# A change to a kernel

A Trainium2 kernel in Tile. Each change is traced through the code before it is run; then its result is given, and at the end why.

## The inputs

From the reference program:

~~~python
D_MODEL = 1024
BATCH = 1
SEQ = 256
DEPTH = 1
CTX_LEN = 256
GRID_W = 64
H_A = 4
DK_A = 128
DV_A = 128
C_A = H_A * DV_A
SHORT_CONV = 5
CHUNK = 64
H_B = 8
N_B = 64
C_B = H_B * N_B
LORA_W = 64
LORA_A = 64
LORA_G = 128
A_COLS = 4 * C_A + 4 * H_A
B_COLS = 3 * C_B + 2 * LORA_W + 2 * LORA_A + LORA_G
IN_COLS = A_COLS + B_COLS + 2 * D_MODEL
N_GROUPS = 4
EXPERTS_PER_GROUP = 8
N_EXPERTS = N_GROUPS * EXPERTS_PER_GROUP
TOP_K = 2
D_EXPERT = 256
NORM_EPS = 1e-6
LNX_EPS = 1e-5 * N_B
kernel_name = 'hybrid_gdn_rwkv7_hmoe_dit_block'
~~~

The reference program's inputs, by name, type and shape:

~~~text
x: float32 [1, 256, 1024]
c: float32 [1, 1024]
ctx: float32 [1, 256, 1024]
c_ctx: float32 [1024]
ada_w: float32 [1, 1024, 6144]
ada_b: float32 [1, 6144]
norm_mix_g: float32 [1, 1024]
norm_ffn_g: float32 [1, 1024]
w_in: float32 [1, 1024, 6032]
gdn_conv: float32 [1, 5, 1536]
gdn_a_log: float32 [1, 2, 4]
gdn_dt_bias: float32 [1, 2, 4]
gdn_onorm_g: float32 [1, 128]
rwkv_mu: float32 [1, 1920]
rwkv_w0: float32 [1, 2, 512]
rwkv_w2: float32 [1, 2, 64, 512]
rwkv_a0: float32 [1, 2, 512]
rwkv_a2: float32 [1, 2, 64, 512]
rwkv_g2: float32 [1, 128, 512]
rwkv_k_k: float32 [1, 512]
rwkv_k_a: float32 [1, 512]
rwkv_r_k: float32 [1, 8, 64]
rwkv_lnx_g: float32 [1, 512]
rwkv_lnx_b: float32 [1, 512]
w_o_a: float32 [1, 512, 1024]
w_o_b: float32 [1, 512, 1024]
w_out: float32 [1, 1024, 1024]
router_grp: float32 [1, 1024, 4]
router_grp_b: float32 [1, 4]
router_exp: float32 [1, 1024, 32]
router_exp_b: float32 [1, 32]
moe_w_gate: float32 [1, 4, 8, 1024, 256]
moe_w_up: float32 [1, 4, 8, 1024, 256]
moe_w_down: float32 [1, 4, 8, 256, 1024]
final_norm_g: float32 [1024]
~~~

## The kernel

This version passes the check below. Parts that the changes do not touch are left out, as marked.

~~~python
import math
from contextlib import ExitStack
import numpy as np
import concourse.bass as bass
import concourse.tile as tile
from concourse import mybir
F32 = mybir.dt.float32
F32R = mybir.dt.float32r
AF = mybir.ActivationFunctionType
ALU = mybir.AluOpType
AX = mybir.AxisListType
PSUM = bass.MemoryType.PSUM
DRAM = bass.MemoryType.DRAM
P = 128
D = 1024
KD = 8
L = 256
W0 = 64
R0 = 4
C = 64
NH = 4
HB = 8
NE = 32
F = 256
CAP = 32
LIM = CAP
EC = math.exp(-0.5)
EPS = 1e-6
LNEPS = 1e-5 * 64
PAR = {}
_off = 0
for _n, _w in (("g1", 8), ("adab", 16), ("mu", 15), ("w0", 8), ("a0", 8), ("kk", 4), ("ka", 4), ("rk", 4),
               ("lg", 4), ("lb", 4), ("conv", 60), ("og", 1), ("alog", 1), ("dtb", 1), ("am", 1), ("bm", 1)):
    PAR[_n] = (_off, _w)
    _off += _w
NPAR = _off
CST = {}
# ... lines 38 to 44 stand in the diff
def constants():
    c = np.zeros((P, NCST), np.float32)
    def put(n, a):
        o, w = CST[n]
        a = np.asarray(a, np.float32)
        c[:a.shape[0], o:o + w] = a.reshape(a.shape[0], w)
    p = np.arange(P)
    put("ident", np.eye(P))
    put("bd", (p[:, None] // 64 == p[None] // 64))
    put("ones", np.ones((P, P)))
    j = p[:, None] % 64
    i = np.arange(64)[None]
    strict = (j < i) * 1.0
    incl = (j <= i) * 1.0
    put("mka", -strict)
    put("mks", strict)
    put("nms", np.where(j < i, 0.0, -1e30))
    put("nmi", np.where(j <= i, 0.0, -1e30))
    half = p // 64
    mr = np.zeros((P, 2, 2, 64))
    for d in range(2):
        mr[:, d] = (np.where(half == d, -1.0, 1.0)[:, None] * incl)[:, None]
    put("mkr", mr)
    put("rst", np.broadcast_to((np.arange(512) % 64 != 0) * 1.0, (P, 512)))
    sc = np.zeros((64, 8))
    dg = np.zeros((64, 8, 8))
    for d in range(2):
        for h in range(NH):
            sc[32 * d + h, h] = 1
            sc[32 * d + 4 + h, 4 + h] = 1
            dg[32 * d + h, d * NH + h, :] = 1
    put("selc", sc)
    put("dgd", dg)
    put("sgn", np.stack([np.where(half == 0, -1, 1), np.where(half == 0, 1, -1)], 1))
# ... lines 79 to 84 stand in the diff
    def __init__(self, ctx, tc, A, dbg=None):
        self.nw = NB["w"]
        self.ctx, self.tc, self.nc, self.A, self.dbg = ctx, tc, tc.nc, A, dbg or {}
    def mm(self, out, lhsT, rhs, start=True, stop=True):
        return self.nc.tensor.matmul(out, lhsT, rhs, start=start, stop=stop)
    def tr(self, out, in_):
        self.nc.tensor.transpose(out, in_, self.cst("ident"))
    def tt(self, out, a, b, op=ALU.mult, eng=None):
        (eng or self.nc.vector).tensor_tensor(out=out, in0=a, in1=b, op=op)
    def ts(self, out, a, s1, op0, s2=None, op1=None, eng=None):
        kw = {} if op1 is None else {"op1": op1}
        (eng or self.nc.vector).tensor_scalar(out=out, in0=a, scalar1=s1, scalar2=s2, op0=op0, **kw)
    def stt(self, out, a, s, b, op0, op1, eng=None):
        (eng or self.nc.vector).scalar_tensor_tensor(out=out, in0=a, scalar=s, in1=b, op0=op0, op1=op1)
    def act(self, out, in_, func=AF.Copy, **kw):
        return self.nc.scalar.activation(out=out, in_=in_, func=func, **kw)
    def copy(self, out, in_, which):
        return self.act(out, in_) if which % 2 else self.nc.vector.tensor_copy(out, in_)
    def move(self, out, in_, eng):
        if eng == "A":
            self.act(out, in_)
        else:
            (self.nc.vector if eng == "V" else self.nc.gpsimd).tensor_copy(out, in_)
# ... lines 108 to 110 left out
    def cst(self, n, rows=P):
        o, w = CST[n]
        return self.cs[0:rows, o:o + w]
    def par(self, n, i=0, rows=P):
        o, w = PAR[n]
        return self.pr[0:rows, o + i:o + i + 1]
    def parw(self, n, rows=P):
        o, w = PAR[n]
        return self.pr[0:rows, o:o + w]
    @staticmethod
    def t(pool, name, *dims, tag=None, bufs=1, w=None, rows=P, dt=F32):
        n = int(np.prod(dims))
        t = pool.tile([rows, w or n], dt, tag=tag or name, bufs=bufs, name=name)[:, 0:n]
        if len(dims) > 1:
            names = "abcdef"[:len(dims)]
            t = t.rearrange(f"p ({' '.join(names)}) -> p {' '.join(names)}", **dict(zip(names, dims)))
        return t
    def e(self, name, *dims, rows=P):
        return self.t(self.pe, name, *dims, tag="e", bufs=NB["e"], w=520, rows=rows)
    def rt(self, name, *dims):
        return self.t(self.prt, name, *dims, tag="rt", bufs=NB["rt"], w=520)
    def psum(self, tag, name="ps"):
        b, w = PSB[tag]
        return (self.ps2 if tag in ("sc", "ch") else self.ps).tile([P, w], F32, tag=tag, bufs=b, name=name)
    def alt(self, *tags, name="ps"):
        self.turn = getattr(self, "turn", 0) + 1
        return self.psum(tags[self.turn % len(tags)], name)
    def rsq(self, out, ps, n, eps_i=0):
        self.act(out, ps, AF.Ln, scale=1.0 / n, bias=self.eps[0:out.shape[0], eps_i:eps_i + 1])
        self.act(out, out, AF.Exp, scale=-0.5)
    def setup(self):
        nc, A, ctx, tc = self.nc, self.A, self.ctx, self.tc
        self.cp = ctx.enter_context(tc.tile_pool(name="const", bufs=1))
        self.dp = ctx.enter_context(tc.tile_pool(name="dscr", bufs=1, space=DRAM))
        self.psx, self.psy = ExitStack(), ExitStack()
        self.ps = self.psx.enter_context(tc.tile_pool(name="ps", bufs=1, space=PSUM))
        self.ps2 = self.psy.enter_context(tc.tile_pool(name="ps2", bufs=1, space=PSUM, side="right"))
        self.cs = self.cp.tile([P, NCST], F32, name="cs")
        self.pr = self.cp.tile([P, NPAR], F32, name="pr")
        nc.scalar.dma_start(self.pr, A["par"])
        nc.scalar.dma_start(self.cs, A["cst"])
        self.eps = self.cp.tile([P, 2], F32, name="eps")
        for i, v in enumerate((EPS, LNEPS)):
            nc.gpsimd.memset(self.eps[:, i:i + 1], v)
        self.mhalf = self.cp.tile([P, 1], F32, name="mhalf")
# ... lines 156 to 167 stand in the diff
        nc.scalar.dma_start(raw, self.A["cT"])
        self.sc = self.cp.tile([P, KD, 32], F32, name="silc")
        nc.gpsimd.memset(self.sc, 0.0)
        self.act(sg, raw, AF.Tanh, scale=0.5)
        self.ts(raw, raw, 0.5, ALU.mult)
        self.stt(self.sc[:, :, 0:2], sg, 1.0, raw, ALU.add, ALU.mult)
        self.mod = self.cp.tile([P, 2, 2, 8], F32, name="mod")
    def spread(self, out, row, x, rows=slice(0, 64)):
        for i in range(2):
            self.mm(out, self.idr[rows, row:row + 1].to_broadcast([rows.stop - rows.start, out.shape[0]]), x[i][rows],
                    start=i == 0, stop=i == 1)
    def both(self, out, sel, h):
        for i in range(2):
# ... lines 181 to 192 stand in the diff
        for r in range(2):
            self.tt(m[:, :, r], pv[:, :, r], par("adab", 2), ALU.add)
            self.stt(m[:, 1, r], m[:, 1, r], 1.0, par("g1", 1)[:, 0], ALU.add, ALU.mult)
    def ada_rest(self, i, tags):
        b, q = divmod(i, 4)
# ... lines 198 to 204 stand in the diff
            self.tt(self.arow[b], self.arow[b], ps, ALU.add)
    def ada_rows(self, b):
        if b == 0:
            self.ascr = self.dp.tile([8, 512], F32, name="adascr")
        br = self.e("abr", 512)
        self.nc.gpsimd.memset(br, 0.0)
        for g in range(4):
            c0 = 2 * D + b * 2048 + g * 512
            self.nc.sync.dma_start(br[32 * g:32 * g + 1, :], self.A["ada_b"][:, c0:c0 + 512])
        self.tt(br, br, self.arow[b], ALU.add)
        for g in range(4):
            self.nc.sync.dma_start(self.ascr[4 * b + g:4 * b + g + 1, :], br[32 * g:32 * g + 1, :])
        self.adascr = self.ascr.rearrange("r n -> (r n)").unsqueeze(0)
    def split(self, hi, lo, x, eng=None):
        self.act(hi, x)
        self.tt(lo, x, hi.bitcast(F32), ALU.subtract, eng=eng or self.nc.gpsimd)
    def make_u(self, raw, pool):
        nc, A = self.nc, self.A
        self.u = self.t(pool, "u", KD, 2, L, tag="c8")
        xr = [self.t(raw, f"xr{i}", KD, L) for i in range(2)]
        xv = A["xT"].rearrange("(k p) n -> p k n", p=P)
        pss = [self.psum("gc", name="ssq") for _ in range(2)]
        for k in range(0, KD, 2):
            for s in range(2):
                x = xr[s][:, k:k + 2, :]
                nc.scalar.dma_start(x, xv[:, k:k + 2, s * L:(s + 1) * L])
                sq = self.e("sq", 2, L)
                self.tt(sq, x, x, eng=nc.gpsimd if s else None)
                for i in range(2):
                    self.mm(pss[s][:, 0:L], self.cst("ones"), sq[:, i, :], start=(k + i == 0),
                            stop=(k + i == KD - 1))
        rs = self.e("rsu", 2, L)
        for s in range(2):
            self.act(rs[:, s, :], pss[s][:, 0:L], AF.Ln, scale=1.0 / D, bias=self.eps[:, 0:1])
        self.act(rs, rs, AF.Exp, scale=-0.5)
        for k in range(KD):
            if k % 4 == 0:
                self.ada_first(k // 4, raw)
            for s in range(2):
                x = xr[s][:, k, :]
                sh, sc = (self.mod[:, i, 1 - s, k:k + 1] for i in range(2))
                self.stt(x, x, sc, rs[:, s, :], ALU.mult, ALU.mult)
                self.act(self.u[:, k, s, :], x, AF.Identity, bias=sh)
    def prefetch(self, ins, name):
        self.lastld = ins.ins
        self.npre += NB["pf"][name]
# ... lines 251 to 253 left out
    def more(self, n, after=None):
# ... lines 255 to 261 left out
    def piece(self, n, i, q, c=0, m=None, cs=None):
        e = 4 * q + i
        src = self.A[n][e].rearrange("p k c -> p (k c)")
        if (n, e) not in self.ew:
            self.ew[n, e] = self.ep[n, e % NSLOT[n]].tile([P, src.shape[1]], F32, tag=f"{n}{e % NSLOT[n]}", name=n)
        w, s = self.ew[n, e], slice(512 * c, 512 * (c + m) if m else None)
        if cs:
            w, src, s = w.rearrange("p (k c) -> p k c", c=D)[:, :, cs], self.A[n][e][:, :, cs], slice(None)
        return self.nc.sync.dma_start(w[:, s], src[:, s]).ins
    def wraw(self):
        return self.t(self.pw, "w", 512, bufs=self.nw)
    def whalf(self, src, pre=None):
        x = self.wraw()
# ... lines 275 to 278 left out
    def proj(self, m, both, tags=("pj",)):
        src = self.A["w_in"][m].rearrange("p k c -> p (k c)")
        ps = self.first.pop(m, None)
        ws = [self.whalf(src[:, i * 512:(i + 1) * 512]) for i in range(0 if ps is None else 1, 2)]
        if ps is None:
            ps = self.alt(*tags, name="pj")
        for i in range(2 - len(ws), 2):
            self.proj_mm(ps, ws[i - 2 + len(ws)], both, range(4 * i, 4 * i + 4))
        return ps
    EARLY = ("pj", "gc", "gc")
    def proj_first(self, m, tag):
        ps = self.psum(tag, "pj")
        self.proj_mm(ps, self.whalf(self.A["w_in"][m].rearrange("p k c -> p (k c)")[:, 0:512]), True, range(4))
        self.first[m] = ps
    def proj_mm(self, ps, w, both, ks):
        o = ps if both else ps[:, L:512]
        for k in ks:
            u = self.u[:, k].rearrange("p s n -> p (s n)") if both else self.u[:, k, 1]
            self.mm(o, w[:, k % 4 * P:(k % 4 + 1) * P], u, start=k == 0, stop=k == KD - 1)
    def shift_cols(self, ps, i, outs):
# ... lines 299 to 302 left out
        tm, s = self.e("shtm", 2, L), self.e("shs", 2, L)
        s0 = 0 if outs[0] is not None else 1
        if s0 == 0:
            self.act(xp[:, 0, 1:257], ps[:, 0:L])
            self.ts(tm[:, 0, :], ps[:, 0:L], self.omu[:, i:i + 1], ALU.mult)
        lv = ps[:, L:512].rearrange("p (r c) -> p c r", r=R0)
        self.act(xp[:, 1, 1:257].rearrange("p (c r) -> p c r", r=R0), lv)
        self.ts(tm[:, 1, :].rearrange("p (c r) -> p c r", r=R0), lv, self.omu[:, i:i + 1], ALU.mult)
        self.tt(s[:, s0:, :], xp[:, s0:, 0:256], xp[:, s0:, 2:258], ALU.add, eng=nc.gpsimd)
        for seg in range(s0, 2):
            self.stt(outs[seg], s[:, seg, :], self.hmu[:, i:i + 1], tm[:, seg, :], ALU.mult, ALU.add)
    def rwkv_lo(self, pool):
# ... lines 315 to 329 left out
        self.w2, self.a2 = self.t(pool, "w2", 512), self.t(pool, "a2", 512)
        nc.sync.dma_start(self.w2, self.A["w2"])
        nc.sync.dma_start(self.a2, self.A["a2"])
# ... lines 333 to 336 left out
    def rwkv_cols(self, pool, n, p, B):
        m0, i = {"k": (20, 4), "v": (24, 8), "r": (16, 0)}[n]
        for seg in range(n == "r", 2):
            B[n, seg] = self.t(pool, f"B{n}{seg}", 2, L, bufs=NB["kvr"])
# ... lines 341 to 344 left out
    def rwkv_v(self, seg, p, Bv, pool):
        vh = self.t(pool, "vh", 4, 2, 2, C, bufs=NB["vh"])
        for slot, d in ((0, 1), (1, 0)):
            self.act(vh[:, :, :, slot, :], self.dv(Bv, d).rearrange("p j (c n) -> p c j n", n=C))
        self.rput(seg, vh.rearrange("p c j a n -> p c (j a n)"), 1024 + 256 * p)
    def rwkv_g(self):
        g = self.cp.tile([P, L], F32, name="bg")
        self.shift_cols(self.proj(30, False, self.EARLY), 14, (None, g))
        self.act(g, g, AF.Tanh, scale=0.5)
# ... lines 354 to 366 left out
    def rwkv_prep(self, seg, p, B, ab, pool):
        nc = self.nc
        ch = lambda x: x.rearrange("p j (c n) -> p c j n", n=C)
# ... lines 370 to 372 left out
        kk, sq = self.rt("kk", 2, L), self.rt("kksq", 2, L)
        self.tt(kk, Bk, self.parw("kk")[:, 2 * p:2 * p + 2].unsqueeze(2).to_broadcast([P, 2, L]), eng=nc.gpsimd)
        self.tt(sq, kk, kk, eng=nc.gpsimd)
        ps = self.alt("pp", "ch", "ch", name="kkn")
        self.mm(ps, self.cst("bd"), f(sq))
        self.rsq(f(sq), ps, 1.0)
        self.tt(kk, kk, sq)
        kh = sq
        self.act(kh, kk, scale=0.5)
        kds, bks, acs = [], [], []
        for d in range(2):
            lw, ic = self.rt("lw", 2, L), self.rt("ic", 2, L)
            for wi, (wt, src, dst) in enumerate(((self.w2, self.Bw, lw), (self.a2, self.Ba, ic))):
                ps = self.alt("pp", "ch", "ch", name="lo")
                for jj in range(2):
# ... lines 388 to 391 left out
                    self.act(o, ps[:, jj * L:(jj + 1) * L], AF.Tanh, scale=0.5,
                             bias=self.hwa[:, wi * 8 + d * 4 + j:wi * 8 + d * 4 + j + 1])
            self.ts(f(lw), f(lw), 0.5, ALU.mult, 0.5, ALU.add)
            cum, ep = self.rt("cum", 2, L), self.rt("ep", 2, 4, C + 1)
            nc.vector.tensor_tensor_scan(out=f(cum), data0=self.cst("rst"), data1=f(lw), initial=0.0,
                                         op0=ALU.mult, op1=ALU.add)
            nc.gpsimd.memset(ep[:, :, :, 0:1], 1.0)
            self.act(ep[:, :, :, 1:C + 1], cum.rearrange("p j (c n) -> p j c n", n=C), AF.Exp, scale=-EC)
            em = ch(cum)
            self.act(f(cum), f(cum), AF.Exp, scale=EC)
# ... lines 402 to 409 left out
            bk = self.t(pool, "bk", 4, 2, 2, C, bufs=NB["bk"])
            self.tt(bk[:, :, :, 1 - d, :], ch(kd), em)
            self.tt(bk[:, :, :, d, :], ch(ic), em)
            self.rput(seg, x4(bk), 512 * d + 256 * p)
            n = 2 if seg else 1
            a = self.t(pool, "ar", 4, 2, n, C, bufs=NB["ar"], w=1024)
            self.tt(a[:, :, :, 0, :], ch(self.dv(kk, d)), ep[:, :, :, 0:C], eng=nc.gpsimd)
            if seg:
                self.tt(a[:, :, :, 1, :], ch(self.dv(B["r", 1], d)), ep[:, :, :, 1:C + 1], eng=nc.gpsimd)
            self.rput(seg, x4(a), 1536 + n * (256 * d + 128 * p))
            kds.append(kd), bks.append(bk), acs.append(a)
        if seg:
            b = kds[0]
            self.tt(b, b, kds[1][:, :, ::-1], ALU.add, eng=nc.gpsimd)
            self.tt(b, b, B["r", 1], eng=nc.gpsimd)
            self.tt(b, b, self.parw("rk")[:, 2 * p:2 * p + 2].unsqueeze(2).to_broadcast([P, 2, L]), eng=nc.gpsimd)
            ps = self.alt("pp", "ch", "ch", name="bps")
            self.mm(ps, self.cst("bd"), f(b))
            self.tt(b, ps.rearrange("p (j n) -> p j n", j=2), B["v", 1])
            nc.sync.dma_start(self.bonscr[:, 2 * p:2 * p + 2, :], b)
        abv = ab.rearrange("p (s j e) n -> p e s j n", s=4, j=4, e=2)
        m = self.cst("mka").unsqueeze(1).to_broadcast([P, 8, C])
        ps = self.psum("sc", name="abps")
        pv = ps.rearrange("p (e s j n) -> p e s j n", e=2, s=4, j=2)
        for e in range(2):
            r = slice(64 * e, 64 * e + 64)
            for s in range(4):
                for j in range(2):
                    for d in range(2):
                        self.mm(pv[64 * d:64 * d + 64, e, s, j, :], bks[d][r, s, j, d, :], acs[d][r, s, j, 0, :])
        for e in range(2):
            for s in range(4):
# ... lines 442 to 480 stand in the diff
            pv = ps.rearrange("p (u c) -> p u c", c=32)
            for u in range(16):
                for d in range(2):
                    r1, r2 = slice(64 * d, 64 * d + 32), slice(64 * d + 32, 64 * d + 64)
                    self.mm(pv[r2, u, :], ab[r1, 16 * q + u, 32:64], t1[r1, 16 * q + u, :])
            for d in range(2):
                r2 = slice(64 * d + 32, 64 * d + 64)
                self.copy(z[r2, us, :], pv[r2], d)
        for q in range(2):
            us = slice(16 * q, 16 * q + 16)
            ps = self.psum(tag, name="zps")[:, 0:512]
            pv = ps.rearrange("p (u c) -> p u c", c=32)
            for u in range(16):
                for d in range(2):
                    r1, r2 = slice(64 * d, 64 * d + 32), slice(64 * d + 32, 64 * d + 64)
                    self.mm(pv[r1, u, :], z[r2, 16 * q + u, :], T[r2, 16 * q + u, 32:64])
            for d in range(2):
                r1 = slice(64 * d, 64 * d + 32)
                self.copy(T[r1, us, 32:64], pv[r1], d)
    def rwkv_step(self, seg, s, T):
        nc = self.nc
        x = lambda name, *dims, bufs=2: self.t(self.prt, name, *dims, bufs=bufs)
        X, A = self.t(self.prx, "rX", 1536, bufs=NB["rX"]), self.t(self.prx, "rA", 512 + 512 * seg, w=1024, bufs=2)
        nc.sync.dma_start(X, self.rscr[seg][s, :, 0:1536])
        nc.sync.dma_start(A, self.rscr[seg][s, :, 1536:])
        BK = X[:, 0:1024].rearrange("p (d j a n) -> p d j a n", d=2, j=4, a=2)
        V = X[:, 1024:1536].rearrange("p (j a n) -> p j a n", j=4, a=2)
        AR = A.rearrange("p (d j a n) -> p d j a n", d=2, j=4, n=C)
        upd = seg == 0 or s < 3
        S, Sb = self.RS, self.RSb
        pc = self.PC[seg][:, :, :, s:s + 1]
        tm, uv = x("rtm", 2, 512), x("ruv", 2, 512)
        if upd:
            KE = self.t(self.prx, "rKE", 2, 4, P, bufs=1)
            self.tt(KE, X[:, 0:1024].rearrange("p (d j n) -> p d j n", d=2, j=4), pc.to_broadcast([P, 2, 4, P]),
                    eng=nc.gpsimd)
            ps = self.psum("sc", name="tmps")
# ... lines 518 to 520 left out
            for d in range(2):
                self.act(tm[:, d, :], ps[:, d * 512:d * 512 + 512], scale=self.cst("sgn")[:, d:d + 1])
            if S is not None:
                Sp = self.t(self.pst, "rS", 2, 4, C, bufs=1)
                for e in range(2):
                    r = slice(64 * e, 64 * e + 64)
                    self.tt(Sp[r], Sb[r, :, :, 64 * e:64 * e + 64], pc[r].to_broadcast([64, 2, 4, C]), eng=nc.gpsimd)
        ps = self.psum("ch", name="vps")
        for j in range(4):
            self.tr(ps[:, j * P:(j + 1) * P], V[:, j].rearrange("p a n -> p (a n)"))
        nc.vector.tensor_copy(uv[64:128, 0, :], ps[64:128, :])
        nc.vector.tensor_copy(uv[0:64, 1, :], ps[0:64, :])
        ak, rbk = x("rak", 2, 4, C), None
        if seg:
            rbk = [self.t(self.prx, "rbk", 2, 2, 2, C, bufs=NB["rbk"]) for _ in range(2)]
        for p in range(2):
            ps = self.psum("sc", name="akps")
            pv = ps.rearrange("p (e x) -> p e x", e=2)
            for e in range(2):
                r = slice(64 * e, 64 * e + 64)
                for j in range(2):
                    for d in range(2):
                        ko, uo = 64 * (1 - d), 64 * d
                        bk, a = BK[r, d, 2 * p + j], AR[r, d, 2 * p + j]
                        self.mm(pv[ko:ko + 64, e, j * C:(j + 1) * C], bk[:, 1 - d, :], a[:, 0, :])
                        if seg:
                            c0 = 128 + (2 * d + j) * C
                            self.mm(pv[ko:ko + 64, e, c0:c0 + C], bk[:, 1 - d, :], a[:, 1, :])
                            self.mm(pv[uo:uo + 64, e, c0:c0 + C], bk[:, d, :], a[:, 1, :])
            for e in range(2):
                self.tt(ak[:, e, 2 * p:2 * p + 2, :], pv[:, e, 0:128].rearrange("p (j n) -> p j n", n=C),
                        self.cst("mks").unsqueeze(1).to_broadcast([P, 2, C]))
            if seg:
                self.tt(rbk[p].rearrange("p e d j n -> p e (d j n)"), pv[:, :, 128:384],
                        self.cst("mkr").unsqueeze(1).to_broadcast([P, 2, 256]))
        rp = self.psum("ch", name="rps")
        rv = rp.rearrange("p (h n) -> p h n", n=C)
        for h in range(8):
            e, j = h % 2, h // 2
            for d in range(2):
                ur, kr = slice(64 * d, 64 * d + 64), slice(64 * (1 - d), 64 * (1 - d) + 64)
# ... lines 562 to 570 left out
        up = self.psum("ch", name="ups")
        uw = up.rearrange("p (h n) -> p h n", n=C)
        for h in range(8):
            for d in range(2):
                ur = slice(64 * d, 64 * d + 64)
                self.mm(uw[ur, h, :], T[ur, s * 8 + h, :], r1[ur, h, :])
        nc.vector.tensor_copy(uv[0:64, 0, :], up[0:64, :])
        self.act(uv[64:128, 1, :], up[64:128, :])
        if upd:
            sp = self.psum("ch", name="sps")
            sv = sp.rearrange("p (d j n) -> p d j n", d=2, j=4)
            if S is not None:
                self.mm(sp, self.cst("ident"), Sp.rearrange("p d j n -> p (d j n)"), start=True, stop=False)
            for h in range(8):
                r = slice(64 * (h % 2), 64 * (h % 2) + 64)
                for d in range(2):
                    self.mm(sv[r, d, h // 2, :], tm[:, d, h * C:(h + 1) * C], uv[:, d, h * C:(h + 1) * C],
                            start=S is None, stop=S is None or h > 5 and d == 1)
            self.RS = self.RSb = self.sbd[s % 2]
            for e in range(2):
                r = slice(64 * e, 64 * e + 64)
                self.copy(self.RSb[r, :, :, 64 * e:64 * e + 64], sv[r], e)
        if seg:
# ... lines 594 to 602 left out
            for d in range(2):
                c0 = s * C if d == 0 else L - (s + 1) * C
# ... lines 605 to 610 left out
    def rwkv_post(self, pool):
        nc, A = self.nc, self.A
        g2 = self.t(pool, "g2", 512)
# ... lines 614 to 617 left out
        yc, sq = self.t(pool, "yc", 4, L), self.t(pool, "ysq", 4, L)
# ... lines 619 to 631 left out
        ps = self.psum("sc", name="gate")
# ... lines 633 to 638 left out
    def gdn_ab(self):
        ps = self.proj(47, True, self.EARLY)
        ab = self.e("abx", 512, rows=64)
# ... lines 642 to 645 left out
    def gdn_conv(self, t, both):
        nc = self.nc
        ps = self.proj(t, both, self.EARLY)
# ... lines 649 to 652 left out
        pv = ps.rearrange("p (s n) -> p s n", s=2)
# ... lines 654 to 665 left out
        ch = lambda x: x.rearrange("p s (c n) -> p s c n", n=C)
# ... lines 667 to 677 left out
    def gdn_cols(self, q):
# ... lines 679 to 683 left out
        for h in range(NH):
# ... lines 685 to 687 left out
            sq = self.e("gsq", ns, 4, C)
# ... lines 689 to 699 left out
        for h in range(NH):
            ps = self.psum("gc", name="rnb")
            self.spread(ps[:, w], r.start + h, rp, r)
            pv = ps[:, w].rearrange("p (s c n) -> p s c n", s=ns, n=C)
# ... lines 704 to 731 left out
    def gdn_rows(self, keep):
        nc = self.nc
        ab = self.abx
        r = lambda n: self.e("g" + n, 512, rows=64)
        x, m, e, u = r("x"), r("m"), r("e"), r("u")
        G = self.t(keep, "gG", 512, rows=64)
# ... lines 738 to 752 left out
        self.act(x, ab, AF.Tanh, scale=0.5)
# ... lines 754 to 758 left out
    def gdn_gate(self, keep, dif):
        nc = self.nc
        G = self.G
        gs = G.rearrange("p (s n) -> p s n", n=C)
        ps = self.alt("gc", name="gcol")
# ... lines 764 to 796 left out
        ps = self.alt("gc", name="gsd")
# ... lines 798 to 801 left out
        pv = ps[:, 0:64].rearrange("p (d h s) -> p d s h", d=2, h=NH)
# ... lines 803 to 813 left out
    def gdn_kk(self, ML):
        for s in range(0, 8, 2):
            ps = self.psum("gc", name="kkp")
            pv = ps.rearrange("p (q h n) -> p q h n", q=2, n=C)
# ... lines 818 to 826 left out
    def gdn_kq(self):
        for s in range(0, 4, 2):
            ps = self.psum("gc", name="kqp")
            pv = ps.rearrange("p (q h n) -> p q h n", q=2, n=C)
# ... lines 831 to 837 left out
    def gdn_step(self, s, T, tmp):
        nc = self.nc
        lat = s >= 4
        S = self.GS
# ... lines 842 to 849 left out
        ps = self.psum("pp", name="gkt")
# ... lines 851 to 854 left out
        ps = self.psum("pp", name="gvt")
# ... lines 856 to 868 left out
        ps = self.psum("gc", name="gup")
# ... lines 870 to 889 left out
        if lat:
            for d in range(2):
                r = slice(64 * d, 64 * d + 64)
                ps = self.psum("gc", name="gop")
                pv = ps[:, 0:256].rearrange("p (h n) -> p h n", h=NH)
# ... lines 895 to 897 left out
                c0 = (s - 4) * C if d == 0 else L - (s - 3) * C
# ... lines 899 to 904 left out
    def gdn_post(self, z, sq, y, c, tag):
# ... lines 906 to 908 left out
        ps = self.psum(tag, name="gon")[:, 0:512]
        pv = ps.rearrange("p (h c n) -> p h c n", h=NH, n=C)
# ... lines 911 to 932 left out
    def out_cols(self, j, i, y, tags, pre=None):
        gt = self.t(self.pe, "gt", L, tag="e1", bufs=NB["e1"])
# ... lines 935 to 940 left out
    def merge_b(self, y, tbs):
        rv = lambda x: x.rearrange("p (r c) -> p r c", r=R0)
        for j in range(KD):
            gt, o = self.out_cols(j, 1, y, ("pj", "ch", "ch"))
# ... lines 945 to 947 left out
    def merge_a(self, y, tbs, m, tmp):
        for j in range(KD):
            gt, o = self.out_cols(j, 0, y, ("pj", "gc", "gc"), "ma")
# ... lines 951 to 965 left out
    def rows(self, gf):
        nc, A = self.nc, self.A
# ... lines 968 to 977 left out
    def bias(self, pool):
        sh, ps = self.t(pool, "sh", P, rows=8), self.alt("pj", "gc", "gc", name="shp")
        self.nc.sync.dma_start(sh, self.adascr[0, D:2 * D].rearrange("(k n) -> k n", k=KD))
        self.nc.tensor.transpose(ps[:, 0:8], sh, self.cst("ident", 8)[:, 0:8])
        sc = self.t(pool, "shc", 8)
        self.nc.vector.tensor_copy(sc, ps[:, 0:8])
        ps = self.alt("pj", "gc", "gc", name="shp")
# ... lines 985 to 987 left out
    def residual(self, x, n, pool):
        nc, rows, cs = self.nc, self.mrow, self.half[n]
# ... lines 990 to 1008 left out
        ps = self.psum("mx", name="lg")
# ... lines 1010 to 1042 left out
    def first_max(self, v, m, sel, tmp, rm):
        sh = list(v.shape)
        wide = lambda x: x.unsqueeze(2).to_broadcast(sh)
# ... lines 1046 to 1049 left out
    def route(self, pool, hold):
# ... lines 1051 to 1057 left out
        gm, ge, gs, gsel, t4, rm = s("gm"), s("ge", 4), s("gs"), s("gsel", 4), s("t4", 4), s("rm")
# ... lines 1059 to 1066 left out
        m1, m2, e1, e2, t8, w1, w2 = s("m1"), s("m2"), s("e1", 8), s("e2", 8), s("t8", 8), s("w1"), s("w2")
# ... lines 1068 to 1087 left out
        ps = self.psum("mx", name="rk")
# ... lines 1089 to 1109 left out
    def moe_quad(self, pool, hold, q, acc):
# ... lines 1111 to 1127 left out
        for t in range(2):
            o = pool.tile([P, 4, CAP], F32, tag="oh", bufs=4, name="oh")
            self.tt(o, self.cst("iota")[:, 0:CAP].unsqueeze(1).to_broadcast([P, 4, CAP]),
                    self.slot[:, t, es].unsqueeze(2).to_broadcast([P, 4, CAP]), ALU.is_equal)
            ow = pool.tile([P, 4, CAP], F32, tag="ohw", bufs=2, name="ohw")
            self.tt(ow, o, self.cw[:, t, es].unsqueeze(2).to_broadcast([P, 4, CAP]))
# ... lines 1134 to 1137 left out
        for hf in range(2):
            ps = self.psum("mx", name="xsp")
            for i in range(4):
                k = hf * 4 + i
# ... lines 1142 to 1144 left out
            self.copy(xs[hf], ps.rearrange("p (k n) -> p k n", k=4), hf)
        ps = self.psum("mx", name="gup")
        for k in range(KD):
            for i in range(4):
                self.mm(ps[32 * i:32 * i + 32, :], xs[k // 4][:, k % 4, 32 * i:32 * i + 32], wgu[i][:, k, :],
                        start=(k == 0), stop=(k == KD - 1))
# ... lines 1151 to 1164 left out
        for n in range(2):
            cs = slice(n * 512, (n + 1) * 512)
            self.tt(y[n], pss[n], self.g2[:, cs])
            for t in range(2):
                self.mm(acc[t][n], ohT[:, t * P:(t + 1) * P], y[n], start=False, stop=(q == 7))
    def overflow(self, pool):
        nc, tc, A = self.nc, self.tc, self.A
# ... lines 1172 to 1174 left out
        hT = pool.tile([P, KD, L], F32, name="ohT")
# ... lines 1176 to 1182 left out
        mo = [self.t(pool, f"mo{t}", D) for t in range(2)]
        for m in mo:
            nc.gpsimd.memset(m, 0.0)
        with tc.For_i(0, NE, 1) as e:
            a = pool.tile([P, KD, 512], F32, name="ova")
            nc.sync.dma_start(a, A["wgu"][bass.ds(e, 1)].rearrange("o p k f -> p (o k) f"))
            b = pool.tile([P, 2, D], F32, name="ovb")
            nc.sync.dma_start(b, A["wd"][bass.ds(e, 1)].rearrange("o p k f -> p (o k) f"))
# ... lines 1191 to 1193 left out
            for t in range(2):
                ps = self.psum("mx", name="ovg")
                for k in range(KD):
                    self.mm(ps, hT[:, k, t * P:(t + 1) * P], a[:, k, :], start=(k == 0), stop=(k == KD - 1))
# ... lines 1198 to 1211 left out
        for t in range(2):
            self.tt(mo[t], mo[t], self.g2)
            for n in range(2):
                cs = slice(n * 512, (n + 1) * 512)
# ... lines 1216 to 1219 left out
    def sums(self, n):
        if not hasattr(self, "rl"):
            self.rl = [[self.rpool.tile([P, 1], F32, tag=f"rl{t}{i}", name="rl") for i in range(2)] for t in range(2)]
        for t in range(2):
            self.act(self.over("gvc", "sqs", 512), self.acc[t][n], AF.Square, scale=D ** -0.5, accum_out=self.rl[t][n])
    def final(self, pool):
        nc = self.nc
        o = [self.t(pool, f"fo{t}", D) for t in range(2)]
        self.sums(1)
        for t in range(2):
            self.tt(o[t][:, self.half[0]], self.acc[t][0], self.gl[:, self.half[0]])
        for t in range(2):
            ro = self.rl[t][0]
            self.ts(ro, ro, self.rl[t][1], ALU.add, EPS, ALU.add)
            self.tt(ro, ro, self.mhalf, ALU.pow, eng=nc.gpsimd)
            for n, cs in enumerate(self.half):
                if n:
                    self.stt(o[t][:, cs], self.acc[t][n], ro, self.gl[:, cs], ALU.mult, ALU.mult)
                else:
                    self.act(o[t][:, cs], o[t][:, cs], scale=ro)
                (nc.sync if n else nc.scalar).dma_start(self.A["out"][t * P:(t + 1) * P, cs], o[t][:, cs])
NSLOT = {"wgu": 6, "wd": 7}
EPA = (("wgu", 0),)
# ... lines 1243 to 1249 stand in the diff
    def colp(v, n):
        return np.ascontiguousarray(v.reshape(n, P).T)
    pr = np.zeros((P, NPAR), np.float32)
    def put(n, a):
        off, w = PAR[n]
        pr[:a.shape[0], off:off + w] = a
    put("g1", colp(g["norm_mix_g"][0], 8))
    put("adab", colp(g["ada_b"][0, :2048], 16))
    put("mu", colp(g["rwkv_mu"][0], 15))
    put("w0", colp(g["rwkv_w0"][0], 8))
    put("a0", colp(g["rwkv_a0"][0], 8))
    put("kk", colp(g["rwkv_k_k"][0], 4))
    put("ka", colp(g["rwkv_k_a"][0], 4))
    put("rk", colp(g["rwkv_r_k"][0], 4))
    put("lg", colp(g["rwkv_lnx_g"][0], 4))
    put("lb", colp(g["rwkv_lnx_b"][0], 4))
    put("conv", np.ascontiguousarray(g["gdn_conv"][0].reshape(5, 12, P).transpose(2, 1, 0).reshape(P, 60)))
    put("og", colp(g["gdn_onorm_g"][0], 1))
    v = np.zeros((64, 4), np.float32)
    for d in range(2):
# ... lines 1270 to 1273 left out
    for i, n in enumerate(("alog", "dtb", "am", "bm")):
        put(n, v[:, i:i + 1])
    o["par"] = pr
    o["cst"] = constants()
    o["cT"] = np.ascontiguousarray(np.stack([g["c"][0], g["c_ctx"]], 0).reshape(2, KD, P).transpose(2, 1, 0))
    o["ada_w"] = g["ada_w"][0]
    o["ada_b"] = g["ada_b"]
    o["xT"] = np.ascontiguousarray(np.concatenate([g["ctx"][0], g["x"][0]], 0).T)
    o["x"] = g["x"][0]
    w = g["w_in"][0]
    cols = np.concatenate([np.arange(0, 2048), np.arange(2064, 6032)])
    wm = w[:, cols[:2048 + 1920]]
    wm = np.concatenate([wm, w[:, 3984:]], 1)
    wab = np.zeros((D, P), np.float32)
# ... lines 1288 to 1290 left out
    wm = np.concatenate([wm, wab], 1)
    o["w_in"] = np.ascontiguousarray(wm.reshape(KD, P, 48, P).transpose(2, 1, 0, 3))
    wo = np.concatenate([g["w_o_a"][0], g["w_o_b"][0]], 0)
    o["w_o"] = np.ascontiguousarray(wo.reshape(KD, P, KD, P).transpose(2, 1, 0, 3))
    o["w2"] = g["rwkv_w2"][0].reshape(P, 512)
    o["a2"] = g["rwkv_a2"][0].reshape(P, 512)
    o["g2"] = g["rwkv_g2"][0]
    o["w_out"] = g["w_out"][0]
    o["rt"] = np.ascontiguousarray(np.concatenate([g["router_grp"][0], g["router_exp"][0]], 1)
                                   .reshape(KD, P, 36).transpose(1, 0, 2))
    o["rb"] = np.concatenate([g["router_grp_b"][0], g["router_exp_b"][0]])[None]
    wg = g["moe_w_gate"][0].reshape(NE, KD, P, F)
    wu = g["moe_w_up"][0].reshape(NE, KD, P, F)
    o["wgu"] = np.ascontiguousarray(np.concatenate([wg, wu], 3).transpose(0, 2, 1, 3))
    o["wd"] = np.ascontiguousarray(g["moe_w_down"][0].reshape(NE, 2, P, D).transpose(0, 2, 1, 3))
    o["gf"] = g["norm_ffn_g"]
    o["gl"] = g["final_norm_g"][None]
    return {k: np.ascontiguousarray(v) for k, v in o.items()}
def build(tc, A, dbg=None, upto="all"):
    def pool(st, name, side="left"):
        return st.enter_context(tc.tile_pool(name=name, bufs=1, side=side, reuse_waits="tile"))
    def hi(n):
        return tc.high_priority(NB["hi"][n]) if n in NB["hi"] else ExitStack()
    with ExitStack() as ctx:
        k = K(ctx, tc, A, dbg)
        k.setup()
        k.rpool = ctx.enter_context(tc.tile_pool(name="rpool", bufs=1))
        base = ExitStack()
        wst = ExitStack()
        k.pw = pool(wst, "w")
        k.pc8, k.pe = (pool(base, n) for n in ("c8", "e"))
        with ExitStack() as mix:
            k.RS = k.RSb = k.GS = None
            k.rwkv_scr()
            pab = pool(mix, "ab")
            chs, rch = ExitStack(), ExitStack()
            with ExitStack() as ph1:
                k.silu_c()
# ... lines 1329 to 1335 stand in the diff
                    k.prt = pool(s, "rt")
                    rg = pool(s, "rgrp")
                    k.first = {}
                    for m, tag in NB["fp"]:
                        k.proj_first(m, tag)
                    k.rwkv_lo(lo)
                    B = [{}, {}]
                    for p in range(2):
                        k.rwkv_cols(kvr, "k", p, B[p])
                        with hi(f"p0{p}"):
                            k.rwkv_prep(0, p, B[p], ab[0], rg)
                    with hi("i0"):
                        t0 = k.inverse(ab[0], pinv, T0, 0)
                    for p in range(2):
                        for n in NB["vr"]:
                            k.rwkv_cols(kvr, n, p, B[p])
                        for seg in range(2):
                            k.rwkv_v(seg, p, B[p]["v", seg], rg)
                        if p < NB["pe"]:
                            with hi(f"p1{p}"):
                                k.rwkv_prep(1, p, B[p], ab[1], rg)
                    for p in range(NB["pe"], 2):
                        with hi(f"p1{p}"):
                            k.rwkv_prep(1, p, B[p], ab[1], rg)
                    with hi("j0"):
                        k.inverse_join(ab[0], pinv, T0, t0, "sc")
                    if NB["zf"]:
                        k.gdn_z()
                        k.gate_cols(range(0, NB["g0"]), ("pj",))
                gp = pool(chs, "gdn")
                k.gdn_scr()
                k.gdn_ab()
                with hi("rw"):
                    k.gdn_rows(gp)
# ... lines 1370 to 1376 left out
                n = {"G": NB["g0"], "R": 0, "r": 0}
# ... lines 1378 to 1380 left out
                def gate():
                    k.gdn_gate(gp, k.t(pab, "gdif", 8, NH, C, tag="ab0"))
                def inv1():
                    t[1] = k.t(mp, "iT", 32, C)
                    x = k.inverse(ab[1], pinv, t[1], 1)
                    k.inverse_join(ab[1], pinv, t[1], x, "sc")
# ... lines 1387 to 1389 left out
                def inv2():
                    t[2] = k.t(pinv, "TG", 32, C, tag="iT")
                    t[3] = k.inverse(t["m"], pinv, t[2], 2)
                def filler():
                    i = nxt("G")
                    k.gate_cols(range(i, i + 1), NB["gt"])
# ... lines 1396 to 1401 left out
                parts = {"K": lambda: k.gdn_cols(0), "Q": lambda: k.gdn_cols(1), "V": k.gdn_v, "G": filler,
                         "R": lambda: k.rwkv_step(0, nxt("R"), T0), "r": latent,
                         "g": gate, "i": inv1, "k": keys, "I": inv2, "q": k.gdn_kq,
                         "J": lambda: k.inverse_join(t["m"], pinv, t[2], t[3], NB["jt"])}
                for x in NB["go"]:
                    with hi(x):
                        parts[x]()
                TG, gm = t[2], n["G"]
            rch.close()
            if not NB["zf"]:
                k.gdn_z()
            k.rwkv_g()
            k.gate_cols(range(gm, max(gm, NB["g1"])), NB["gu"])
# ... lines 1415 to 1417 left out
            with hi("g0"):
                for i in range(NB["gi"]):
                    k.gdn_step(i, TG, gx)
            pw = k.pw
            if NB["w2"]:
                k.pw = pool(chs, "w2")
                k.nw = NB["w2"]
            k.gate_cols(range(max(gm, NB["g1"]), 16), ("pj", "ch", "ch"))
            tbs = k.t(pab, "tbs", KD, L, tag="ab1")
            with ExitStack() as s:
                po = pool(s, "post")
                with hi("po"):
                    y = k.rwkv_post(po)
                with hi("mb"):
                    k.merge_b(y, tbs)
            with hi("gs"):
                for i in range(NB["gi"], 8):
                    k.gdn_step(i, TG, gx)
            chs.close()
# ... lines 1437 to 1442 left out
            for i, ws in enumerate(EP0):
                ep.update(dict.fromkeys(ws, pool(ctx, f"ep{i}", "right")))
            k.wr, k.br = k.t(hold, "wr", KD, 36), k.t(hold, "br", 36)
            k.nc.scalar.dma_start(k.wr, A["rt"])
# ... lines 1447 to 1457 left out
            sq = k.RY
# ... lines 1459 to 1475 left out
        with ExitStack() as me:
# ... lines 1477 to 1497 left out
            with tc.tile_pool(name="mp", bufs=1) as mp:
# ... lines 1499 to 1501 left out
        with tc.If(n > 0):
            with tc.tile_pool(name="ov", bufs=1) as ovp:
                k.overflow(ovp)
                k.sums(0)
        with tc.tile_pool(name="fp", bufs=1) as fp:
            k.final(fp)
_OUTS = [((256, 1024), "float32")]
def kernel(**inputs):
# ... lines 1510 to 1513 left out
    arrays, A = {}, {}
    for name, a in layout(inputs).items():
        arrays[f"in_{name}_dram"] = a
        A[name] = nc.dram_tensor(f"in_{name}_dram", a.shape, F32, kind="ExternalInput").ap()
    A["out"] = nc.dram_tensor("out_0_dram", (L, D), F32, kind="ExternalOutput").ap()
# ... lines 1519 to 1522 left out
~~~

## The check

Each version is built for the chip and then run in the instruction-level simulator with its race detector on. The run must end, and the outputs must be finite and agree with the reference within bounds. A version can fail by a data race, a semaphore race, a deadlock, NaN or inf, wrong values, a read of memory that it has not written, or a refusal by the build. The simulator fills memory that was never written with NaN and refuses most reads of bytes that still belong to an earlier tile. Tile gives a tile its slot at its first write; tiles of one tag take their slots in the order in which the code first writes them, while other ready work may be reordered; a deadlock over slots is found when the kernel is built. The race detector takes semaphore waits and drains, with what follows from them, as order. Queue order serves between TensorE's matmuls and transposes, except in the row-tile case below; on another engine it does not order a compute instruction's write after an earlier compute instruction's read, whatever the distance. It also counts as data races, when nothing orders them, two engines on one PSUM bank and 32-partition quadrant, reads included; two matmuls from different row tiles of one tiling mode into one bank and quadrant; and two Pool instructions in which different Q7 cores both read or both write the same 16 partitions, the cores being counted from each operand's start partition. A wait on an engine's compute instruction covers its earlier compute instructions. Most reads of SBUF or PSUM bytes last written under another tensor's name are refused, padding included.

## Change 1, to the kernel above

~~~diff
--- before.py
+++ after.py
@@ -38,7 +38,7 @@
 _off = 0
 for _n, _w in (("ident", 128), ("bd", 128), ("ones", 128), ("mka", 64), ("mks", 64), ("mkr", 256), ("nms", 64),
                ("nmi", 64), ("rst", 512), ("selc", 8), ("dgd", 64), ("sgn", 2), ("lt", 128), ("iota", 32),
-               ("hot", 35)):
+               ("hot", 35), ("low", 1)):
     CST[_n] = (_off, _w)
     _off += _w
 NCST = _off
@@ -79,6 +79,7 @@
     put("lt", (p[:, None] < p[None]))
     put("iota", np.broadcast_to(np.arange(32), (P, 32)))
     put("hot", np.broadcast_to(np.arange(35) == 3, (P, 35)))
+    put("low", (p % 32 >= 16) * 1.0)
     return c
 PSB = {"pp": (1, 512), "sc": (1, 1024), "pj": (1, 512), "gc": (2, 512), "ch": (2, 512), "mx": (4, 512)}
 class K:
@@ -156,12 +157,9 @@
         nc.gpsimd.memset(self.mhalf, -0.5)
         self.idr = self.cp.tile([P, P], F32R, name="idr")
         self.act(self.idr, self.cst("ident"))
-    def ada_mm(self, ps, cols, ks, tile):
-        for k in ks:
-            for g, c0 in enumerate(cols):
-                w = tile()
-                self.nc.sync.dma_start(w, self.A["ada_w"][k * P:(k + 1) * P, c0:c0 + 512])
-                self.mm(ps[32 * g:32 * g + 32, :], self.sc[:, k, :], w, start=(k == ks[0]), stop=(k == ks[-1]))
+    def ada_mm(self, ps, w, k, groups, start, stop):
+        for i, g in enumerate(groups):
+            self.mm(ps[32 * g:32 * g + 32, :], self.sc[:, k, :], w[:, i * 512:(i + 1) * 512], start=start, stop=stop)
     def silu_c(self):
         nc = self.nc
         raw, sg = self.e("craw", KD, 2), self.e("csg", KD, 2)
@@ -181,12 +179,18 @@
             self.mm(out, sel[:, h].rearrange("p d n -> p (d n)"), self.Gp[i][0:64], start=i == 0, stop=i == 1)
     def ada_first(self, hf, pool):
         ps = self.psum(NB["at"][0], name="ada0")[:, 0:512]
-        self.ada_mm(ps, [v * D + hf * 512 for v in range(2)], range(KD), lambda: self.t(pool, "aw", 512, bufs=12))
-        a = self.e("a0", 512, rows=64)
-        self.nc.vector.tensor_copy(a, ps[0:64, :])
+        for k in range(KD):
+            w = self.t(pool, "aw", 1024, bufs=6)
+            self.nc.sync.dma_start(w.rearrange("p (v c) -> p v c", v=2),
+                                   self.A["ada_w"][k * P:(k + 1) * P, 0:2 * D].rearrange("p (v c) -> p v c", v=2)[:, :, hf * 512:hf * 512 + 512])
+            self.ada_mm(ps, w, k, (2 * (k % 2), 2 * (k % 2) + 1), k < 2, k > 5)
+        a = self.e("a0", 512)
+        self.nc.vector.tensor_copy(a, ps)
         pt = self.psum(NB["at"][1], name="adat")
         for j in range(4):
-            self.nc.tensor.transpose(pt[:, j * 64:(j + 1) * 64], a[:, j * P:(j + 1) * P], self.cst("ident", 64)[:, 0:64])
+            for i in range(2):
+                r = slice(64 * i, 64 * i + 64)
+                self.mm(pt[:, j * 64:(j + 1) * 64], a[r, j * P:(j + 1) * P], self.cst("ident")[r, r], start=i == 0, stop=i == 1)
         pv = pt[:, 0:256].rearrange("p (j v r) -> p v r j", j=4, v=2)[:, :, 0:2]
         m = self.mod[:, :, :, 4 * hf:4 * hf + 4]
         par = lambda n, v: self.parw(n).rearrange("p (v k) -> p v k", v=v)[:, :, 4 * hf:4 * hf + 4]
@@ -198,7 +202,10 @@
         if i == 0:
             self.arow = [self.e(f"arow{j}", 512) for j in range(2)]
         ps = self.alt(*tags, name="ada")
-        self.ada_mm(ps, [2 * D + b * 2048 + g * 512 for g in range(4)], (2 * q, 2 * q + 1), self.wraw)
+        for k in (2 * q, 2 * q + 1):
+            w = self.t(self.pwa, "wa", 2048, bufs=NB["wa"])
+            self.nc.sync.dma_start(w, self.A["ada_w"][k * P:(k + 1) * P, 2 * D + b * 2048:2 * D + (b + 1) * 2048])
+            self.ada_mm(ps, w, k, range(4), k % 2 == 0, k % 2 == 1)
         if q == 0:
             self.copy(self.arow[b], ps, NB["aa"])
         else:
@@ -442,39 +449,54 @@
                 self.tt(abv[:, e, s, 2 * p:2 * p + 2], pv[:, e, s], m[:, 0:2])
     def inverse(self, ab, pool, T, which):
         nc = self.nc
-        kc = NB["ip"][which]
         rows = [slice(32 * b, 32 * b + 32) for b in range(4)]
-        sq = lambda n: self.t(pool, n, 32, 32, bufs=NB["imt"])
-        mt, xt, tm = sq("imt"), sq("ixt"), self.t(pool, "itm", 288)
+        wide = lambda n: self.t(pool, n, 32 * 32 + 32, bufs=NB["imt"])
+        sq = lambda x: x[:, 0:1024].rearrange("p (c i) -> p c i", i=32)
+        both = lambda x: x.rearrange("p (b r) -> p b r", b=2)[:, :, 0:512].rearrange("p b (c i) -> p b c i", i=32)[:, :, :, 0:16]
+        mtw, xtw, tm = wide("imt"), wide("ixt"), self.t(pool, "itm", 128)
+        mt, xt, md, xd = sq(mtw), sq(xtw), both(mtw), both(xtw)
         by_i = lambda x: x.rearrange("p c i -> p i c")
-        xf = xt.rearrange("p c i -> p (c i)")
-        nc.gpsimd.memset(xf, 0.0)
-        nc.gpsimd.memset(xf[:, 0:1024:33], 1.0)
+        nc.gpsimd.memset(xtw, 0.0)
+        nc.gpsimd.memset(xtw[:, 0:1024:33], 1.0)
         for b in (1, 3):
             self.move(ab[rows[b], :, 0:32], ab[rows[b], :, 32:64], NB["im"][2 * (b // 2)])
         nc.vector.transpose(out=by_i(mt), in_=by_i(ab[:, :, 0:32]))
-        tp = self.t(pool, "itp", 31 * max(kc, 1))
-        for j in range(31):
-            n = 31 - j
-            for lo, hi, eng, buf in ((0, min(kc, j + 1), nc.gpsimd, tp), (kc, j + 1, nc.vector, tm)):
-                if hi <= lo:
-                    continue
-                b = [P, hi - lo, n]
-                t = buf[:, 0:(hi - lo) * n].rearrange("p (c i) -> p c i", i=n)
-                o = xt[:, lo:hi, j + 1:]
-                self.tt(t, xt[:, lo:hi, j:j + 1].to_broadcast(b), mt[:, j, j + 1:].unsqueeze(1).to_broadcast(b), eng=eng)
-                self.tt(o, o, t, ALU.add, eng=eng)
+        for j in range(15):
+            n = 15 - j
+            b = [P, 2, j + 1, n]
+            t = tm[:, 0:2 * (j + 1) * n].rearrange("p (b c i) -> p b c i", b=2, i=n)
+            o = xd[:, :, 0:j + 1, j + 1:]
+            self.tt(t, xd[:, :, 0:j + 1, j:j + 1].to_broadcast(b), md[:, :, j:j + 1, j + 1:].to_broadcast(b))
+            self.tt(o, o, t, ALU.add)
         nc.vector.transpose(out=by_i(T[:, :, 0:32]), in_=by_i(xt))
-        for b in (1, 3):
-            self.move(T[rows[b], :, 32:64], T[rows[b], :, 0:32], NB["im"][1 + 2 * (b // 2)])
-            nc.gpsimd.memset(T[rows[b], :, 0:32], 0.0)
-        t1 = sq("imt")
+        t1 = sq(wide("imt"))
         nc.vector.transpose(out=by_i(t1), in_=xt)
         return t1
     def inverse_join(self, ab, pool, T, t1, tag):
         nc = self.nc
         rows = [slice(32 * b, 32 * b + 32) for b in range(4)]
-        z = self.t(pool, "ixt", 32, 32, bufs=NB["imt"])
+        z = self.t(pool, "ixt", 32 * 32 + 32, bufs=NB["imt"])[:, 0:1024].rearrange("p (u c) -> p u c", c=32)
+        v16 = lambda ps: ps[:, 0:512].rearrange("p (u c) -> p u c", c=16)
+        nc.gpsimd.memset(z, 0.0)
+        pv = v16(self.psum(tag, name="zps"))
+        for u in range(32):
+            for r in rows:
+                self.mm(pv[r, u, :], ab[r, u, 0:32], t1[r, u, 0:16])
+        self.act(z[:, :, 0:16], pv, scale=self.cst("low"))
+        pv = v16(self.psum(tag, name="zps"))
+        for u in range(32):
+            for r in rows:
+                self.mm(pv[r, u, :], z[r, u, :], T[r, u, 16:32])
+        self.tt(T[:, :, 16:32], T[:, :, 16:32], pv, ALU.add)
+        pv = v16(self.psum(tag, name="zps"))
+        for u in range(32):
+            for r in rows[0::2]:
+                self.mm(pv[r, u, :], T[r, u, 0:32], z[r, u, 0:16])
+        for r in rows[0::2]:
+            self.tt(t1[r, :, 0:16], t1[r, :, 0:16], pv[r], ALU.add)
+        for b in (1, 3):
+            self.move(T[rows[b], :, 32:64], T[rows[b], :, 0:32], NB["im"][1 + 2 * (b // 2)])
+            nc.gpsimd.memset(T[rows[b], :, 0:32], 0.0)
         for q in range(2):
             us = slice(16 * q, 16 * q + 16)
             ps = self.psum(tag, name="zps")[:, 0:512]
@@ -1243,7 +1265,7 @@
 EP0 = ((("wgu", 1), ("wd", 0)), (("wgu", 2), ("wd", 1)))
 EP1 = (("wgu", 3), ("wgu", 4), ("wd", 2))
 PRE = (("wgu", 0), ("wgu", 1), ("wgu", 2), ("wd", 0), ("wgu", 3), ("wd", 1), ("wd", 2), ("wd", 3))
-NB = {'st': 2, 'ys': 'PP', 'yc': [1, 1], 'hn': 'VAVA', 'im': 'AAPP', 'e': 7, 'rt': 13, 'w': 10, 'e1': 4, 'o2': 2, 'kvr': 2, 'cv': 'PVVPPVPPPVVV', 'g1': 3, 'g2': 0, 'imt': 1, 'gi': 0, 'hi': {'gp': 2000, 'R': 2000, 'i': 2000, 'gs': 2000, 'I': 2000, 'J': 2000, 'p11': 200, 'j0': 1500, 'g': 400, 'V': -400, 'rw': 2000}, 'zf': 1, 'g0': 1, 'pe': 0, 'vr': 'vr', 'jt': 'pp', 'go': 'KGGgGGRRGRRikIVGQqJrrrrG', 'rX': 1, 'rbk': 2, 'ixt': 1, 'vh': 2, 'bk': 4, 'ar': 3, 'gm': 7, 'fp': [[28, 'pj'], [29, 'gc'], [20, 'gc'], [21, 'ch'], [22, 'ch']], 'at': ['pp', 'sc'], 'pf': {'ma': 2, 'oo': 0.5}, 'pm': 8, 'aa': 1, 'gr': 0, 'gu': ['pj', 'gc', 'gc'], 'gq': 2, 'gk': 2, 'w2': 12, 'ip': [0, 0, 4], 'gt': ['pj']}
+NB = {'st': 2, 'wa': 1, 'ys': 'PP', 'yc': [1, 1], 'hn': 'VAVA', 'im': 'AAPP', 'e': 7, 'rt': 13, 'w': 10, 'e1': 4, 'o2': 2, 'kvr': 2, 'cv': 'PVVPPVPPPVVV', 'g1': 3, 'g2': 0, 'imt': 1, 'gi': 0, 'hi': {'gp': 2000, 'R': 2000, 'i': 2000, 'gs': 2000, 'I': 2000, 'J': 2000, 'p11': 200, 'j0': 1500, 'g': 400, 'V': -400, 'rw': 2000}, 'zf': 1, 'g0': 1, 'pe': 0, 'vr': 'vr', 'jt': 'pp', 'go': 'KGGgGGRRGRRikIVGQqJrrrrG', 'rX': 1, 'rbk': 2, 'ixt': 1, 'vh': 2, 'bk': 4, 'ar': 3, 'gm': 7, 'fp': [[28, 'pj'], [29, 'gc'], [20, 'gc'], [21, 'ch'], [22, 'ch']], 'at': ['pp', 'sc'], 'pf': {'ma': 2, 'oo': 0.5}, 'pm': 8, 'aa': 1, 'gr': 0, 'gu': ['pj', 'gc', 'gc'], 'gq': 2, 'gk': 2, 'w2': 12, 'gt': ['pj']}
 def layout(inp):
     g = {k: np.asarray(v) for k, v in inp.items()}
     o = {}
@@ -1329,7 +1351,7 @@
                 with ExitStack() as s:
                     k.make_u(pool(s, "xr"), k.pc8)
                 ab = [k.t(pab, f"ab{i}", 32, C) for i in range(2)]
-                pinv = pool(chs, "inv")
+                k.pwa, pinv = pool(chs, "wa"), pool(chs, "inv")
                 T0 = k.t(pinv, "iT", 32, C)
                 with ExitStack() as s:
                     lo, kvr = pool(s, "lo"), pool(s, "kvr")
~~~

### Trace

**Step 1. Hunks.**
- H1/H2: new constant `low`, 1 column, 1.0 where p % 32 ≥ 16.
- H3: `ada_mm` takes a loaded `w`, quadrant groups and flags.
- H4: `ada_first` uses tag `aw` at 1024 columns, 6 bufs. `ps` (tag `pp`) is written in four quadrants and `a` has 128 rows. The transposes become matmul pairs into `pt` (tag `sc`).
- H5: `ada_rest` makes one 2048-column load per k, tag `wa`, 1 buf, pool `pwa`.
- H6: `inverse` uses 1056-column `imt`/`ixt`, `itm` at 128, and a 15-trip loop over two 16×16 blocks. `itp` is removed and the T moves leave.
- H7: `inverse_join` gains three matmul stages into `zps`, a memset of `z` and the moved T moves.
- H8: NB gains `wa` and loses `ip`.
- H9: pool `wa` opens in `chs`.

**Step 2. `ada_first`, accumulation.** Even k writes quadrants 0 and 1; odd k writes 2 and 3.
- `k < 2` starts at k=0 (groups 0,1) and k=1 (groups 2,3); `k > 5` stops at k=6 and k=7.
- Each quadrant gets one start and three adds.
- `self.sc[:, k, :]` has 128 rows, so all matmuls share one row tile and differ in column tile.
- All 128 partitions and 512 columns are written before `tensor_copy(a, ps)`, and the zero columns of `sc` give finite zeros.
- `aw` takes 6 × 4096 B = 24576 B, equal to the old 12 × 2048 B.

This part closes.

**Step 3. `ada_first`, the matmul pairs.** The line is `self.mm(pt[:, j*64:(j+1)*64], a[r, j*P:(j+1)*P], self.cst("ident")[r, r], start=i == 0, stop=i == 1)`.
- j=0, i=0: operands on partitions 0–63, K=64, M=128, N=64. The output is `pt` partitions 0–127, columns 0–63.
- j=0, i=1: operands on partitions 64–127, the same output bytes.
- j=3: the same pair at columns 192–255, bytes 768–1023, still the first bank of `sc`.

The Trainium skill, "TensorE: Matmul & The Clock Gate", says the row tile follows the operands' start partition. So i=0 is row tile 0 and i=1 is row tile 64, both of shape 64×128.

Does anything order them beyond the queue? In the first call both wait only on `a` and `cs`. No instruction of another engine reads `pt` between them; the first reader is `self.tt(m[:, :, r], pv[:, :, r], ...)` after all eight. Tile gives two TensorE writes to one tile queue order only.

The Trainium skill, "PSUM — Partial Sum Buffer", states that different row tiles may not reach one bank together. It also reports a measured collision error for such writes into one bank and quadrant. The check excludes row tiles from queue order and counts this pair as a data race.

The old transposes all started at partition 0. The race is new, covers all four quadrants, and exists on every schedule, at the first `ada_first(0, raw)` in `make_u`.

The arithmetic itself is right: even-k and odd-k partial sums add, and column v·32+r matches `pv`.

**Step 4. Could the build refuse Step 3 first?** Both operands are fp32 SBUF with equal start partitions (0 or 64). The output is fp32 PSUM in one bank. Operands of this form are legal, so no printed line refuses them.

**Step 5. `ada_rest` and `wa`.**
- b=0 loads columns 2048–4095 and b=1 loads 4096–6143, the same span as the old four groups.
- Flags are start at even k and stop at odd k, per quadrant.
- With one slot, load k+1 waits for the four matmuls of k. Those need `ps`, whose slot is taken at the first matmul, after the first load. No cycle appears in the printed lines.
- The caller of `ada_rest` is left out, so whether `pwa` is open then cannot be read. If `chs` is closed by that point, the build would object, but that rests on unseen lines.

**Step 6. Space.**
- `wa` adds 8192 B.
- `imt` and `ixt` add 128 B each.
- `itm` drops 640 B and `itp` drops up to 496 B.
- `cs` adds 4 B.

The net growth is about 7.3 KiB while `chs` is open. Most pool contents are left out, so the total cannot be formed. A refusal is possible but not shown.

**Step 7. `inverse`, views.** `both` splits 1056 into two halves of 528 = 16·32+16. Block 1 element (c,i) lies at 528+32c+i, which is `xt[16+c, 16+i]`, the second diagonal block.
- The highest index addressed is 528+480+15 = 1023.
- `mtw[1024:1056]` is never written, and `md` never addresses it.
- `xtw` is zeroed in full. The stride-33 memset writes 0, 33, …, 1023.

No unwritten byte is read.

**Step 8. `inverse`, loop.** `tm` needs 2(j+1)(15−j) columns: j=0 needs 30, j=7 needs 128, j=14 needs 30. The maximum equals the 128 allocated. Each `t` is written and then read on VectorE, with Tile's waits. Operands are partition plus three dims and all start at partition 0.

`t1` reuses the single `imt` slot after the last read of `md`. `z` reuses `ixt` after both transposes. The removed GpSimd branch takes its own waits on `tp`, `xt` and `mt` with it.

**Step 9. `inverse_join`, new matmuls.** For each `r` the operands and output share partitions 32b..32b+31, giving tile (32b, 32b).
- Different row tiles write the same bank but different quadrants, so the race rule is not met.
- u=0 writes columns 0–15 and u=31 writes 496–511, all in one bank.
- Every matmul has start and stop set, and clearing bits leaves earlier data intact.
- Stages 1 and 2 write all four quadrants before the full reads.
- Stage 3 writes quadrants 0 and 2, and only `pv[r]` for those rows is read.

Each `tt` has one PSUM input. PSUM access closes here.

**Step 10. `inverse_join`, reads and values.**
- `ab[r, u, 0:32]` on rows 1 and 3 was filled by the moves in `inverse`.
- `T[:, :, 0:32]` was written by the transpose before stage 2 reads columns 16–31.
- `z` is zeroed, then columns 0–15 are written with `low` masking rows below 16.
- Stage 1 gives the off-diagonal block of `ab` times the first inverse block, on rows 16–31.
- Stage 2 contracts over those rows with the second block of T and adds into rows 0–15, columns 16–31. This has the form of the existing 32→64 join, with the sign carried by `mka` for `ab[0]` and `ab[1]`.
- Stage 3 reads T after the update, but rows 0–15 of `z` are zero, so only rows 16–31 of T count. Those rows are unchanged.
- The later stages overwrite `z[r2]` before reading it, and the T moves follow stage 2.

`memset(z)` and the T memsets on GpSimd write the same partitions from different Q7 cores, but the T memsets follow stage 2, which follows `memset(z)` through its read of `z`. The GpSimd move (`im[3]`='P') keeps equal start partitions for source and destination. No fault is shown.

**Step 11. Weighing.** The certain fault is Step 3: matmuls from row tiles 0 and 64 write one bank and the same quadrants of `pt` with only queue order between them, early in `make_u`. A refusal for space or for the lifetime of `pwa` would come earlier, but neither follows from printed lines. The inverse rewrite traces clean. The forecast is a data race in PSUM in `ada_first`.

Verdict before the run: it fails with a data race (chance of passing: 6 in 100).

### Result

The version failed with a data race.

~~~text
PsumBankConflict: PSUM bank conflict (core 0): PE WRITE(adat_193) and the earlier PE WRITE(adat_193) both use PSUM bank 4, partitions 0-31, and nothing orders them: the earlier instruction is PE instruction #33 and engine PE is only synchronized with PE instructions through #32. PSUM collision: two Tensor Engine matmuls from different row tiles (stationary operands at SBUF partitions 0 and 64, tiling mode 64x128) write the same PSUM bank quadrant (partitions 0-127 and 0-127) without ordering. The PE array runs different row tiles of one tiling mode concurrently; on trn2 this is NRT error 1004 (PSUM_COLLISION) at 4 or more fp32 columns per matmul and silently wrong sums at 1-2 columns.
Prior Instruction I-194 :  PE Matmult wait:S[DVE_49]>=14 out=[dt.float32@adat_193_set:[[1024, 128], [1, 64]]] in=[dt.float32@cs_66_set:[[1678, 64], [1, 64]], dt.float32@a0_191_set:[[520, 64], [1, 128]]] start_tensor_calc=True stop_tensor_calc=False tile_size=(64, 128) tile_position=(0, 0) 
Current Instruction I-195 :  PE Matmult out=[dt.float32@adat_193_set:[[1024, 128], [1, 64]]] in=[dt.float32@cs_66_set+107456:[[1678, 64], [1, 64]], dt.float32@a0_191_set+33280:[[520, 64], [1, 128]]] start_tensor_calc=False stop_tensor_calc=True tile_size=(64, 128) tile_position=(64, 0) 
~~~

## Trying a fix

Step 3 found this fault: I-194 and I-195 are the `i=0` and `i=1` matmuls of `j=0` into `adat_193`, at tile positions (0, 0) and (64, 0), both covering PSUM bank 4, partitions 0-127. The repair must keep the sum of halves within one row tile; both operands can span all 128 rows.

~~~diff
--- before.py
+++ after.py
@@ -190,6 +190,6 @@
         for j in range(4):
             for i in range(2):
-                r = slice(64 * i, 64 * i + 64)
-                self.mm(pt[:, j * 64:(j + 1) * 64], a[r, j * P:(j + 1) * P], self.cst("ident")[r, r], start=i == 0, stop=i == 1)
+                self.mm(pt[:, j * 64:(j + 1) * 64], a[:, j * P:(j + 1) * P], self.cst("ident")[:, 64 * i:64 * i + 64],
+                        start=i == 0, stop=i == 1)
         pv = pt[:, 0:256].rearrange("p (j v r) -> p v r j", j=4, v=2)[:, :, 0:2]
         m = self.mod[:, :, :, 4 * hf:4 * hf + 4]
~~~

Both matmuls now contract over 128 rows from partition 0, so one row tile writes `pt` and queue order serves. The 64-column slices of `ident` select rows 0-63 and 64-127 of `a`, and accumulation adds them; all rows of `a` are written and finite. No space is added. The risk left is what the early stop hid: about 7.3 KiB of growth, the lifetime of `pwa` and the rewritten inverse. The printed lines of these show no fault. Chance of passing: 80 in 100.

The patched version passed the check.

The run confirms the patch on the simulator, though not on a chip. It cures the fault: both matmuls of a pair span 128 rows, the queue orders them, and all of the change is kept. It gives up only the 64-row contractions. The try's "must" is too strict: putting the two halves in different PSUM banks and adding them afterwards would also keep the row tiles apart. The forecast's "about 7.3 KiB of growth" is about 7.1 KiB (7316 B by the terms of Step 6). The early stop did not hide that growth or the lifetime of `pwa`: the failing version had already been built with both, so only the rewritten inverse and the other later lines had still to be run. The inverse hunks ran only with the rest, so no run proves them alone.

## Why change 1 failed

The deciding rule is in the Trainium skill, "PSUM — Partial Sum Buffer", and in the check: different row tiles of one tiling mode may not write one bank and quadrant without synchronisation, and the queue supplies none. Before the change the transposes all started at partition 0 and shared one row tile.

A chip would be harmed: that page reports error 1004 at 4 or more fp32 columns, and these matmuls write 64 (not run on a chip).

The trace in hindsight. Step 3 decided it.

One figure in Step 6 is off: its terms sum to 8192 + 128 + 128 − 640 − 496 + 4 = 7316 B, about 7.1 KiB, not 7.3 KiB.

Step 5 (the caller of `ada_rest` and the lifetime of `pwa`) and Step 6 (the space total) rested on left-out lines and were left open. The build was accepted and the simulator ran, which settles both, and also Step 4: no refusal came first. The failing run stopped in `make_u`, so it tests nothing in Steps 7–10. The patched version keeps those lines, with the repair confined to `ada_first`, so they pass the check there.

To carry over. When a change splits a contraction into matmuls whose operands start at different partitions, check whether their outputs share a PSUM bank and quadrant. Queue order does not order different row tiles of one tiling mode, even when `start`/`stop` describe a correct sum.
